# A change to a kernel

A Trainium2 kernel in raw Bass. Each change is traced through the code before it is run; then its result is given, and at the end why.

## The inputs

From the reference program:

~~~python
D_MODEL = 1024
BATCH = 1
SEQ = 512
DEPTH = 1
CTX_LEN = 256
GRID_W = 64
MIX_WIDTH = 2 * D_MODEL
SSD_DINNER = MIX_WIDTH // 2
SSD_HEADDIM = 64
SSD_HEADS = SSD_DINNER // SSD_HEADDIM
SSD_GROUPS = 2
SSD_STATE = 64
SSD_CHUNK = 128
SSD_CONV_CH = SSD_DINNER + 2 * SSD_GROUPS * SSD_STATE
GDN_WIDTH = MIX_WIDTH - SSD_DINNER
GDN_HEADDIM = 128
GDN_HEADS = GDN_WIDTH // GDN_HEADDIM
GDN_CHUNK = 64
GDN_CONV_CH = 3 * GDN_WIDTH
CONV_K = 5
N_DIR = 2
D_FF = 4 * D_MODEL
EPS = 1e-6
IN_SIZES = (SSD_DINNER, SSD_CONV_CH, N_DIR * SSD_HEADS, GDN_CONV_CH, GDN_WIDTH, N_DIR * GDN_HEADS, N_DIR * GDN_HEADS)
IN_DIM = sum(IN_SIZES)
_first_inputs = first_inputs
_narrow_inputs = first_inputs
DEPTH_2 = 2
MLA_HEADS = 8
QK_NOPE_DIM = 64
QK_ROPE_DIM = 32
V_HEAD_DIM = 64
Q_LORA_RANK = 384
KV_LORA_RANK = 256
ROPE_THETA = 10000.0
Q_BLOCK = 128
MLA_WIDTH = MLA_HEADS * V_HEAD_DIM
POOL_WINDOWS = (2, 4, 8, 16)
POOL_GROUP_DIM = 64
SG_HEADS = 4
SG_HEAD_DIM = 64
SG_CHUNK = 128
def setup_inputs(seed=0):
    out = dict(first_inputs(seed))
    for name, value in second_inputs(seed + 1).items():
        if name != "x":
            out[name + "_2"] = value
    return out
def setup_inputs(seed=0):
    import zlib
    import numpy as np
    out = dict(_drawn_inputs(seed))
    spreads = {}
    factors = {'ssd_D': 8.0,
     'mix_norm_2': 8.0,
     'q_norm_2': 8.0,
     'kv_norm_2': 8.0,
     'w_uq_2': 6.133,
     'pool_scale_2': 8.0,
     'sg_norm_2': 8.0,
     'b_s_2': 8.0,
     'ffn_norm_2': 7.516}
    for name, (base, spread) in spreads.items():
        noise = np.random.default_rng([zlib.crc32(name.encode()), seed]).standard_normal(out[name].shape)
        drawn = base * np.exp(spread * noise) if base else spread * noise
        out[name] = __import__('jax').numpy.asarray(drawn.astype(out[name].dtype))
    for name, factor in factors.items():
        out[name] = (out[name] * factor).astype(out[name].dtype)
    return out
~~~

## The kernel

This version passes the check below. Parts that the changes do not touch are left out, as marked.

~~~python
import numpy as np
from contextlib import ExitStack
import concourse.bass as bass
from concourse import mybir
F32, F32R, BF16, I32 = mybir.dt.float32, mybir.dt.float32r, mybir.dt.bfloat16, mybir.dt.int32
ACT = mybir.ActivationFunctionType
ALU = mybir.AluOpType
AX = mybir.AxisListType
P = 128
D = 1024
KB = D // P
CTX, LAT = 256, 512
TOK = CTX + LAT
CH = 128
NCH = TOK // CH
NCTX = CTX // CH
# ... lines 17 to 19 left out
NH = SH + GH
# ... lines 21 to 26 left out
CONVW = 2 + CTX + 2 + (LAT // ROW) * (ROW + 2)
# ... lines 28 to 78 left out
def layout(x, c, ctx, c_ctx, w_mod, b_mod, norm1_g, w_in, ssd_conv_w, ssd_conv_b, ssd_dt_bias, ssd_A_log,
# ... lines 80 to 83 left out
    def units(w, cols=None, k0=0, kc=None):
        w = np.asarray(w)
        w = w if cols is None else w[:, cols]
        kc = kc or w.shape[0] // P
        w = w[k0 * P:(k0 + kc) * P]
        return np.ascontiguousarray(w.reshape(kc, P, -1, P).transpose(2, 1, 0, 3).reshape(-1, P, kc * P))
    def col(v):
        return np.asarray(v).reshape(-1, P).T
    a = {}
    w_in = np.asarray(w_in)[0]
    oz, ox, odt, oq, og, oa, ob = np.cumsum([0, 1024, 1280, 32, 3072, 1024, 16]).tolist()
    r = np.arange
    cols = np.concatenate([oq + 1024 + r(2048), ox + r(1280), oq + r(1024)])
# ... lines 97 to 104 stand in the diff
    for j in range(4):
        stream[f"up{j}"] = units(np.asarray(w_mlp1)[0], 1024 * j + r(1024))
        stream[f"down{j}"] = units(np.asarray(w_mlp2)[0], k0=8 * j, kc=8)
    for l in range(2):
        w2 = np.asarray(w_in_2)[l]
        t1, t2 = 640 + r(16), 656 + r(16)
        cols = np.concatenate([r(640), 1184 + r(256), t1, t2, t2, t1, 672 + r(64), 672 + r(256), 928 + r(256)])
        stream[f"win{l}"] = units(w2, cols)
        cols = np.concatenate([np.concatenate([96 * h + 64 + r(16), 96 * h + 80 + r(16), 96 * h + 80 + r(16),
                                               96 * h + 64 + r(16), 96 * h + r(64)]) for h in range(MH)])
        def joined(w, n):
            return np.ascontiguousarray(w.reshape(-1, n, P, w.shape[2]).transpose(0, 2, 1, 3).reshape(-1, P, n * w.shape[2]))
        stream[f"uq{l}"] = joined(units(np.asarray(w_uq_2)[l], cols), 2)
        wk = np.asarray(w_ukv_2)[l]
        stream[f"uk{l}"] = joined(units(wk, np.concatenate([128 * h + r(64) for h in range(MH)])), 4)
        stream[f"uv{l}"] = joined(wk[:, np.concatenate([128 * h + 64 + r(64) for h in range(MH)])].reshape(2, P, 512), 2)
        stream[f"wo{l}"] = units(np.asarray(w_o_2)[l])
        g, u = units(np.asarray(w_gate_2)[l]), units(np.asarray(w_up_2)[l])
        gu = np.stack([g, u], 1).reshape(-1, P, 1024)
# ... lines 124 to 159 left out
class Need:
    def __init__(self, eng):
        self.eng, self.seen, self.per, self.i, self.off = eng, {}, None, None, {}
    def __call__(self, sem, k=1, lag=0):
        name = sem.name
        if self.per is not None and name in self.per:
            self.off[name] = self.off.get(name, 0) + k
            base = self.seen.get(name, 0) + self.off[name] - lag
            self.eng.wait_ge(sem, self.i * self.per[name] + base)
            return
        self.seen[name] = self.seen.get(name, 0) + k
        if self.seen[name] - lag > 0:
            self.eng.wait_ge(sem, self.seen[name] - lag)
    def skip(self, sem, k=1):
        d = self.off if self.per is not None and sem.name in self.per else self.seen
        d[sem.name] = d.get(sem.name, 0) + k
# ... lines 176 to 182 left out
def build_kernel(nc, a, out):
    ctx = ExitStack()
    with ctx:
        base = 16512
        tensors = {}
        def at(name, kb, shape, dt=F32):
            tensors[name] = nc.alloc_sbuf_tensor_at(name, [shape[0], int(np.prod(shape[1:]))], dt, offset=base + int(kb * 1024))
            return tensors[name]
        def v3(t, n):
            return t[:, :].rearrange("p (n t) -> p n t", n=n)
        def sem(name):
            return ctx.enter_context(nc.semaphore(name))
        bank = [ctx.enter_context(nc.psum_tensor(f"bank{i}", [P, 512], F32)) for i in range(8)]
# ... lines 196 to 204 left out
        modv = at("modv", 34.5, (P, 96))
        aff = at("aff", 35, (P, 48))
# ... lines 207 to 212 left out
        def vc(n, i=0, k=None):
            o, w = VOFF[n]
            return vec[:, o + i:o + i + (k or w - i)]
# ... lines 216 to 242 left out
        fq, rk, lrk, sk, fq2 = (at(n, kb, (P, w)) for n, kb, w in (
            ("fq", 35.28125, 32), ("rk", 35.40625, 48), ("lrk", 35.59375, 48), ("sk", 207.625, 48), ("fq2", 35.78125, 32)))
        xt = at("xt", 100, (P, KB * TOK))
        sq = [at(f"sq{s}", 124 + 3 * s, (P, TOK)) for s in range(2)]
# ... lines 247 to 256 stand in the diff
        wsmhi = at("wsmhi", 160, (P, 512), F32R)
        wsmlo = at("wsmlo", 162, (P, 512), F32R)
        xb, ab, ee = (at(n, 165 + 2 * i, (P, 288)) for i, n in enumerate(("xb", "ab", "ee")))
        ea = at("ea", 171, (P, 48))
        raw_loaded = [sem(f"raw_loaded{s}") for s in range(2)]
        hi_ready, lo_ready, unit_done, out_taken = (sem(n) for n in ("hi_ready", "lo_ready", "unit_done", "out_taken"))
        const_loaded, x_loaded, small_loaded = (sem(n) for n in ("const_loaded", "x_loaded", "small_loaded"))
        mod_loaded = [sem(f"mod_loaded{s}") for s in range(4)]
        c_loaded, c_ready, mod_summed, tap_ready = (
            sem(n) for n in ("c_loaded", "c_ready", "mod_summed", "tap_ready"))
        identr_ready, pads_ready = sem("identr_ready"), sem("pads_ready")
        sq_ready, sq_used, root_ready, scaled, hi_out, lo_out = (
            sem(n) for n in ("sq_ready", "sq_used", "root_ready", "scaled", "hi_out", "lo_out"))
        small_by_act, smallw_ready, small_full, small_act, gates_full = (
            sem(n) for n in ("small_by_act", "smallw_ready", "small_full", "small_act", "gates_full"))
# ... lines 272 to 278 stand in the diff
            sem(n) for n in ("eps_hi_ready", "eps_lo_ready", "norm_ln", "norm_rs", "ysum_full", "yn_ready"))
        yn_loaded = [sem(f"yn_loaded{s}") for s in range(2)]
        zg_dram = nc.dram_tensor("zg_scratch", (16, P, LAT), F32).ap()
        def has_ctx(u):
            return u < 25
        def conv_ops(u):
# ... lines 285 to 295 stand in the diff
            pe.wait_ge(hi_ready, u + 1)
            pe.wait_ge(lo_ready, u + 1)
            for s in range(kc):
# ... lines 299 to 341 left out
        C, DB0, S, KD, PM, DT0, DT1, VN, QE, QKD, VB = ([at(f"{n}{q}", kb + 2 * q, (P, 512)) for q in range(4)] for n, kb in (
            ("C", 0), ("DB", 8), ("S", 36), ("KD", 52), ("PM", 140), ("DU", 148), ("DT1", 156), ("VN", 164), ("QE", 172),
            ("QKD", 180), ("VB", 188)))
        DB1 = [at(f"DC{q}", kb, (P, 512)) for q, kb in enumerate((room(11), room(12), room(15), 28.25))]
# ... lines 346 to 356 left out
        (xw_ready, st_full, st_taken, sc_full, sc_copied, cp_full, cp_ready, l_full, l_ready,
# ... lines 358 to 361 left out
         e6t_full, d64_ready, dt64_ready, dt_ready, ktm_full, kd_ready, egb_full, qe_ready, ks_full,
         r_ready, dr_full, nv_ready, o_full, o_added, s_full, s_ready, xv_stored) = (sem(n) for n in scan_names)
# ... lines 364 to 373 stand in the diff
        y_dram = nc.dram_tensor("y_scratch", (P, KB * LAT), F32).ap()
        v_dram = nc.dram_tensor("v_scratch", (P, NCH * GH * GK), F32).ap()
        at_dram = nc.dram_tensor("at_scratch", (4 * NCH, P, 512), F32).ap()
        qk_dram = nc.dram_tensor("qk_scratch", (4 * (NCH - NCTX), P, 512), F32).ap()
# ... lines 378 to 383 left out
        def lat_pair(q, t):
            return (q % 2 * (NCH - NCTX) + GSEQ[q % 2][t] - NCTX) * 2 + q // 2
# ... lines 386 to 399 left out
        def row_part(x, n):
            a = slice(x * P + 64 * n, x * P + 64 * n + 64)
            src = (g if x < 4 else eg)[:, :].rearrange("p (d c x) -> p d c x", d=2, c=NCH)
            c, h = ((0, 4), (SH, NH)) if x == 0 else ((2, 6), (SH, NH)) if x in (1, 6) else ((2 + 2 * (x % 2), 4 + 2 * (x % 2)), (0, SH))
            src = src[:, :, c[0]:c[1], h[0]:h[1]]
# ... lines 405 to 409 left out
        def ex(ap, n):
            return ap.broadcast_to((P, n))
# ... lines 412 to 462 left out
        (q_ready, q_used, t_ready, t_hi, t_lo, back_loaded, xr_loaded, v_ready, tab_loaded,
# ... lines 464 to 467 left out
         fin_pool, out_stored) = (sem(n) for n in block_names)
# ... lines 469 to 495 left out
        for gr in range(6):
# ... lines 497 to 505 left out
            return 32 + 22 * l + 8 * j + i
        tiles = nc.Block()
# ... lines 508 to 523 stand in the diff
                    if not isinstance(u, int) or u >= 2:
                        sp_.wait_ge(hi_ready, u - 1)
                        sp_.wait_ge(lo_ready, u - 1)
                    src = a["s_" + job.name]
                    src = src[j] if isinstance(j, int) else src[bass.ds(j, 1)].rearrange("o p n -> (o p) n")
                    sp_.dma_start(raw[k][:, 0:job.kc * P], src).then_inc(raw_loaded[k], 16)
                if True:
# ... lines 531 to 536 stand in the diff
                            if m == 16:
# ... lines 538 to 544 stand in the diff
                    return
            stream(JOB["qkvx"])
            def zg_load(b):
# ... lines 548 to 551 left out
            def store_pair(i):
# ... lines 553 to 556 left out
                if c >= NCTX:
                    for d in range(2):
                        sp_.wait_ge(qk_ready, 2 * (i - 4) + d + 1)
                        sp_.dma_start(qk_dram[(d * (NCH - NCTX) + c - NCTX) * 2 + hg], QK1[d][:, :]).then_inc(qk_stored[d], 16)
# ... lines 561 to 624 left out
            def load_scores(t, q):
                if t > NCTX:
                    sp_.wait_ge(o_full, 4 * (t - NCTX - 1) + q + 1)
                elif q == 0:
                    sp_.wait_ge(r_ready, 4)
                sp_.dma_start(QKD[q][:, :], qk_dram[lat_pair(q, t)]).then_inc(qkd_loaded[q], 16)
# ... lines 631 to 636 left out
            def load_z(ci):
                src = zg_dram[KB:2 * KB, :, ci * P:(ci + 1) * P].rearrange("b p n -> p b n")
                sp_.dma_start(v3(zc[ci % 2], KB), src).then_inc(z_loaded[ci % 2], 16)
# ... lines 640 to 672 left out
            for q in range(4):
                c = GSEQ[q % 2][0]
                sp_.dma_start(VB[q][:, :], v_dram[:, c * D + 512 * (q // 2):c * D + 512 * (q // 2) + 512]).then_inc(vb_loaded[q], 16)
# ... lines 676 to 696 left out
            sp_.dma_start(v3(gate, KB), zg_dram[0:KB].rearrange("b p n -> p b n")).then_inc(back_loaded, 16)
            sp_.wait_ge(r_ready, 20)
            sp_.wait_ge(o_full, 16)
            sp_.dma_start(v3(xr, KB), a["xt"].rearrange("p (b t) -> p b t", b=KB)[:, :, CTX:TOK]).then_inc(xr_loaded, 16)
# ... lines 701 to 710 left out
        def _(pe):
# ... lines 712 to 736 left out
            def transposes(u):
                pe.wait_ge(sil_ready, conv_ops(u + 1))
                need(tm_taken, 2, lag=2)
                src = bf if u == 24 else sil
# ... lines 741 to 743 left out
            def cumulative_gates():
                need(small_act, 1)
                gav = ga[:, :].rearrange("p (c x) -> p c x", c=NCH)
                for d in range(2):
                    src, o = gav[:, :, d * NH:(d + 1) * NH], slice(d * 144, (d + 1) * 144)
# ... lines 749 to 752 left out
            def gate_transposes(xs, bk):
                for n, x in enumerate(xs):
# ... lines 755 to 765 left out
            def block_products(u, s):
# ... lines 767 to 772 left out
                for n, (w, x) in enumerate(((w_hi, hh), (w_hi, hl), (w_lo, hh))):
                    first, last = s == 0 and n == 0, s == KB - 1 and n == 2
                    if has_ctx(u):
# ... lines 776 to 787 stand in the diff
                    mm = block_products(u, s)
                mm.then_inc(unit_done, 1)
                if u == 2:
# ... lines 791 to 878 left out
            A, B = bank[0:4], bank[4:8]
# ... lines 880 to 1002 left out
            def gate_rows(t, q):
# ... lines 1004 to 1007 left out
                pe.matmul(B[q][:, :], rowcol((GSEQ[q % 2][t] - NCTX) * 4 + q % 2 * 2 + q // 2), grow[6][:, :], start=True, stop=True).then_inc(egb_full, 1)
            def state_read(t, q):
                if t >= NCTX:
                    pe.wait_ge(qe_ready, 4 * (t - NCTX) + q + 1)
# ... lines 1012 to 1018 left out
            def new_values(t, q):
# ... lines 1020 to 1022 left out
                else:
                    pe.wait_ge(vb_loaded[q], 16)
                    pe.wait_ge(kd_ready, q + 1)
# ... lines 1026 to 1032 stand in the diff
                    mm = pe.matmul(B[q][:, o], VN[q][:, o], QKD[q][:, o], start=False, stop=True)
                mm.then_inc(o_full, 1)
            def state_step(t, q):
                if t >= NCTX:
                    pe.wait_ge(o_added, 4 * (t - NCTX) + q + 1)
# ... lines 1038 to 1040 left out
            def square_sums(gr):
                pe.wait_ge(y_taken, 7 + gr)
                pe.wait_ge(q_ready, 7 + gr)
                for b in range(4):
                    o = 512 * gr + b * P
                    mm = pe.matmul(B[2 + gr][:, :], const("ones"), v3(xtm, NCH)[:, NCTX:NCH, o:o + P], start=(b == 0), stop=(b == 3))
# ... lines 1047 to 1114 left out
            for k, (b, e) in enumerate(WOUT):
# ... lines 1116 to 1121 left out
                for s in range(KB):
# ... lines 1123 to 1127 left out
                    hi, lo = ((yshi, yslo), (yghi, yglo))[e]
# ... lines 1129 to 1141 left out
            for l in range(2):
# ... lines 1143 to 1269 left out
                for j, (gu, dn) in enumerate(ffn_jobs(l)):
# ... lines 1271 to 1276 left out
                             (lambda s: (f_lo, f_lo_0 + f_gu(l, j, s) + 1)) if b == 0 else None)
            group_sum(5, accx, bank[7]).then_inc(gsum_full, 1)
        @block.scalar
# ... lines 1280 to 1287 stand in the diff
                if b >= 2:
                    act.wait_ge(sq_used, b - 1)
                act.activation(sq[b % 2][:, :], v3(xt, KB)[:, b, :], ACT.Square).then_inc(sq_ready, 1)
            act.wait_ge(sq_used, KB)
            for bk, lo, hi in ((bank[5], 0, CTX), (bank[4], CTX, TOK)):
                act.activation(root[:, lo:hi], bk[:, 0:hi - lo], ACT.Ln, bias=EPS, scale=1.0 / D).then_inc(root_ready, 1)
# ... lines 1294 to 1297 left out
            split_hi(act, 1, 1, KB)
            for b in range(KB):
                need(scaled, 2)
# ... lines 1301 to 1306 stand in the diff
            def silu(u):
                act.wait_ge(conv_done, u + 1)
# ... lines 1309 to 1319 left out
                if dst is not None:
                    act.activation(dst[:, 0:CTX], c[:, 0:CTX], ACT.Silu, bias=vc("convb", u, 1)).then_inc(sil_ready, 1)
# ... lines 1322 to 1324 left out
                act.activation(lat.rearrange("p (r c) -> p r c", r=8), rows(c, CTX + 2), ACT.Silu,
                               bias=vc("convb", u, 1)).then_inc(sil_ready, 1)
# ... lines 1327 to 1344 left out
            for u in range(job.n + 2):
                if u < job.n:
# ... lines 1347 to 1355 left out
                    lo = 0 if has_ctx(u) else CTX + 2
# ... lines 1357 to 1359 left out
                    act.activation(cacc[u % 2][:, lo:CONVW - 4], cbuf[u % 2][:, lo:CONVW - 4], ACT.Identity,
                                   scale=vc("convw", u * TAPS, 1)).then_inc(tap_ready, 1)
# ... lines 1362 to 1371 left out
                if u == 4:
                    act.activation(ea[:, :], vc("alog"), ACT.Exp).then_inc(act_done, 1)
                    need(small_dve)
                    act.activation(ee[:, :], ab[:, :], ACT.Exp, scale=-1.0).then_inc(act_done, 1)
                    act.wait_ge(act_done, 2)
# ... lines 1377 to 1379 left out
                if u == 6:
                    need(gates_full)
                    act.wait_ge(gp_ready, 1)
                    for t, src in ((eg, g), (er, bank[4]), (et, bank[5])):
                        act.activation(t[:, :], src[:, 0:288], ACT.Exp).then_inc(cum_taken, 1)
# ... lines 1385 to 1396 left out
                if u == 15:
                    act.wait_ge(gp_ready, 2)
                    for x in range(7):
                        src, dst = row_part(x, 0)
# ... lines 1401 to 1435 left out
            for b in range(16):
# ... lines 1437 to 1443 left out
                act.activation(stg[b % 2][:, :], bank[b % 2][:, :], ACT.Identity if b < GH else ACT.Silu).then_inc(out_taken, 1)
# ... lines 1445 to 1457 left out
            A, B = bank[0:4], bank[4:8]
            def corner(t, q, full):
                act.wait_ge(full, 4 * t + q + 1)
                src, dst = h4(A[q][:, :]), h4(PM[q][:, :])
                if full is p6_full:
                    r, c = (slice(64, 128), slice(0, 64)) if q % 2 == 0 else (slice(0, 64), slice(64, 128))
                    src, dst = src[r, :, c], dst[r, :, c]
                act.activation(dst, src, ACT.Identity, scale=-1.0).then_inc(pm_ready, 1)
            def load_corners(t, q):
                act.dma_start(C[q][:, :], at_dram[pair_of(q, t)]).then_inc(pre_loaded[q], 16)
            def first_inverse(ci, hp):
# ... lines 1469 to 1472 left out
                        corner(0, q, p5_full)
                if (ci, hp) == (3, 4):
# ... lines 1475 to 1481 stand in the diff
                need(sc_full)
                if ci:
# ... lines 1484 to 1507 left out
            def load_values(t, q):
# ... lines 1509 to 1513 left out
                act.dma_start(VB[q][:, :], v_dram[:, c * D + 512 * (q // 2):c * D + 512 * (q // 2) + 512]).then_inc(vb_loaded[q], 16)
            def root_ln(n, src, dst, scale):
                act.activation(dst[:, :], src[:, :], ACT.Ln, bias=EPS if n < 2 else 0.0, scale=scale).then_inc(norm_ln, 1)
# ... lines 1517 to 1542 left out
            for b in range(KB):
                if b % 4 == 0:
                    act.wait_ge(yn_loaded[b // 4], 16)
                act.activation(blk(yshi, b), blk(ynb[b // 4], b % 4), ACT.Identity, scale=vc("ssdn", b, 1)).then_inc(t_hi, 1)
            act.wait_ge(back_loaded, 16)
            for h in range(GH):
                act.activation(blk(gate, h), blk(gate, h), ACT.Silu).then_inc(gate_silu, 1)
            def square(key, src, acc, scale=1.0):
# ... lines 1551 to 1556 left out
                act.activation(sqr[n % 2][:, :], src, ACT.Square, scale=scale).then_inc(xsq_ready, 1)
            def gain(g, b):
                return fm[:, b:b + 1] if g == 1 else vc(("ffn0", "mixn1", "ffn1")[g - 2], b, 1)
            def stream_block(name, b):
                g = GROUP[name]
                act.wait_ge(taken, taken_0 + first_out[name] + b + 1)
                if 1 <= g <= 4:
                    act.activation(blk(ahi, b), blk(xr, b), ACT.Identity, scale=gain(g, b)).then_inc(a_hi, 1)
# ... lines 1565 to 1567 left out
            def group_rs(g):
                act.wait_ge(gsum_full, gsum_full_0 + g + 1)
                act.activation(lnb[:, :], bank[7][:, :], ACT.Ln, bias=EPS, scale=1.0 / D).then_inc(gln, 1)
# ... lines 1571 to 1607 left out
            for b in range(KB):
                act.wait_ge(tm_ready, tm_ready_0 + b + 1)
                act.activation(blk(ahi, b), tt[b % 2][:, :], ACT.Identity, bias=aff[:, 32 + b:33 + b]).then_inc(a_hi, 1)
# ... lines 1611 to 1627 left out
            for l in range(2):
# ... lines 1629 to 1633 left out
                for i in range(12):
                    split(job.u0 + i)
                    if i == 0:
                        group_rs(gr)
                        if l == 0:
                            act.wait_ge(ray_ready, ray_ready_0 + 1)
                            act.activation(lnb[:, :], tt[1][:, :], ACT.Ln, bias=EPS, scale=1.0 / D).then_inc(rb_ready, 1)
# ... lines 1641 to 1698 left out
                def pooled_hi(b):
                    act.wait_ge(pw_full, pw_full_0 + 2 * l + b + 1)
                    act.activation(blk(bhi, 4 + b), bank[7][:, :], ACT.Identity, scale=vc(f"psc{l}", b, 1)).then_inc(mix_hi, 1)
                for m in range(n_att):
# ... lines 1703 to 1705 left out
                    act.activation(eb[m % 3][:, :], bank[m % 3][:, :], ACT.Exp, bias=smal[:, m % 3:m % 3 + 1],
                                   accum_out=smal[:, 3 + m % 3:4 + m % 3]).then_inc(e_ready, 1)
# ... lines 1708 to 1719 left out
                for j, (gu, dn) in enumerate(ffn_jobs(l)):
                    for b in range(gu.n):
# ... lines 1722 to 1726 left out
                        if b % 2 == 0:
                            act.activation(rt[1][:, :], rt[0][:, :], ACT.Silu).then_inc(silu_ready, 1)
# ... lines 1729 to 1736 left out
        def _(dve):
            need = Need(dve)
            marked = [0]
            def after(ins):
# ... lines 1741 to 1789 stand in the diff
                        dve.scalar_tensor_tensor(out=tmp[b % 2][:, lo:hi], in0=xv[:, b, lo:hi], scalar=aff[:, 8 * m + b:8 * m + b + 1],
                                                 in1=rstd[:, lo:hi], op0=ALU.mult, op1=ALU.mult).then_inc(scaled, 1)
                if b >= 1:
                    c = b - 1
                    need(hi_out, 2)
                    dve.wait_ge(scaled, 2 * c + 2)
                    for lo, hi, m in ((0, CTX, 1), (CTX, TOK, 0)):
                        dve.scalar_tensor_tensor(out=hlo[:, c * TOK + lo:c * TOK + hi], in0=tmp[c % 2][:, lo:hi],
                                                 scalar=modv[:, 2 * c + m:2 * c + m + 1], in1=hhi[:, c * TOK + lo:c * TOK + hi].bitcast(F32),
                                                 op0=ALU.add, op1=ALU.subtract).then_inc(lo_out, 1)
# ... lines 1800 to 1802 left out
            def conv(u):
                dve.wait_ge(tap_ready, u + 1)
                lo = 0 if has_ctx(u) else CTX + 2
                acc, src = cacc[u % 2][:, lo:CONVW - 4], cbuf[u % 2]
                for k in range(1, TAPS):
                    x, w = src[:, lo + k:CONVW - 4 + k], vc("convw", u * TAPS + k, 1)
                    if k < TAPS - 1:
                        after(dve.scalar_tensor_tensor(out=acc, in0=x, scalar=w, in1=acc, op0=ALU.mult, op1=ALU.add))
                    else:
                        dve.scalar_tensor_tensor(out=acc, in0=x, scalar=w, in1=acc, op0=ALU.mult, op1=ALU.add).then_inc(conv_done, 1)
            for u in range(job.n):
# ... lines 1814 to 1833 left out
                if u == 14:
                    dve.wait_ge(rk_ready, 3)
                    dve.wait_ge(cum_taken, 3)
                    after(dve.tensor_copy(sk[:, :], bank[6][:, 288:336]))
# ... lines 1838 to 1842 left out
                    for d in range(2):
                        part = d4(ng)[:, d, :, 0:SH]
                        after(dve.tensor_tensor(part, part, lndt[:, :].rearrange("p (c x) -> p c x", c=NCH)[:, :, d * NH:d * NH + SH], ALU.add))
                        after(dve.tensor_tensor(d4(xw)[:, d], spc[:, :, d * NH:(d + 1) * NH], d4(er)[:, d], ALU.mult))
                        for n, (t, f, op) in enumerate(((g, key3(lrk), ALU.add), (ng, key3(lrk), ALU.add), (ng, bc8(lnbeta, d), ALU.add),
                                                        (eg, key3(rk), ALU.mult), (er, bc8(beta, d), ALU.mult), (er, key3(rk), ALU.mult))):
                            part = d4(t)[:, d, :, SH:NH]
                            ins = dve.tensor_tensor(part, part, f, op)
                            if n < 5 or d == 0:
                                after(ins)
                    ins.then_inc(gp_ready, 1)
                if u == 16:
                    dve.wait_ge(row_parts, 2)
                    dve.wait_ge(gp_ready, 2)
                    for x in range(7):
                        src, hi = row_part(x, 0)
# ... lines 1859 to 1865 stand in the diff
            def pair_masks(i):
                c, hg = i // 2, i % 2
# ... lines 1868 to 1874 left out
                if c >= NCTX:
# ... lines 1876 to 1898 left out
            def inverse_steps(n):
# ... lines 1900 to 1918 left out
                for s in (2 * m, 2 * m + 1):
                    if s < 31:
                        for ch in pair:
                            t, col, row, dst = eliminate(ch, s)
                            dve.wait_ge(inv_done[ch], 2 + 2 * s)
                            dve.tensor_tensor(t, col, row, ALU.mult).then_inc(inv_done[ch], 1)
                        for ch in pair:
                            t, col, row, dst = eliminate(ch, s)
# ... lines 1927 to 1941 left out
            def state_added(n):
# ... lines 1943 to 1950 left out
                for e in range(2):
                    o = (d * NCH + c) * 8 + 4 * e
                    ins = dve.tensor_tensor(h4(htmp[:, e * CTX:(e + 1) * CTX]), h4(slot(t - 1)[:, e]), scal4(etb[:, o:o + 4], 64), ALU.mult)
                after(ins)
                dve.tensor_tensor(slot(t), h4(htmp[:, :], 2), h4(bank[3][:, :], 2), ALU.add).then_inc(st_taken, 1)
# ... lines 1956 to 1982 left out
            dve.scalar_tensor_tensor(out=fq2[:, :].rearrange("p (h c) -> p h c", h=GH), in0=bank[4][:, 0:32].rearrange("p (h c) -> p h c", h=GH),
                                           scalar=EPS, in1=fq[:, :].rearrange("p (c h) -> p h c", c=4), op0=ALU.add, op1=ALU.mult).then_inc(fq_ready, 1)
            A, B = bank[0:4], bank[4:8]
# ... lines 1986 to 1998 left out
            def y_times_z(ci, gr):
# ... lines 2000 to 2003 left out
                dve.wait_ge(z_loaded[ci % 2], z_loaded_0 + 16 * (ci // 2 + 1))
# ... lines 2005 to 2008 left out
            def scaled_x(ci, gr):
# ... lines 2010 to 2014 left out
                dve.tensor_tensor(xd[gr][:, :].rearrange("p (h e) -> p h e", h=8),
                                  xtm[:, c * D + gr * 512:c * D + (gr + 1) * 512].rearrange("p (h e) -> p h e", h=8),
                                  scal4(vc("ssdD", 8 * gr, 8), 64), ALU.mult).then_inc(xd_ready, 1)
# ... lines 2018 to 2053 left out
            def gated_query(t, q):
                c = GSEQ[q % 2][t]
                qs = v3(qf, GH)[:, 4 * (q // 2):4 * (q // 2) + 4, (c - NCTX) * P:(c - NCTX + 1) * P]
                dve.wait_ge(egb_full, 4 * (t - NCTX) + q + 1)
                dve.tensor_tensor(h4(QE[q][:, :]), qs, h4(B[q][:, :]), ALU.mult).then_inc(qe_ready, 1)
            def right_side(t, q):
# ... lines 2060 to 2062 left out
                for j in range(4):
                    s, o = slice(j * P, (j + 1) * P), dcol(d, c, SH + 4 * (q // 2) + j)
                    ins = dve.scalar_tensor_tensor(out=VN[q][:, s], in0=B[q][:, s], scalar=neg_eg[:, o:o + 1], in1=VB[q][:, s],
                                                   op0=ALU.mult, op1=ALU.add)
                ins.then_inc(r_ready, 1)
            def output(t, q):
                c = GSEQ[q % 2][t]
                dst = v3(ofm, GH)[:, 4 * (q // 2):4 * (q // 2) + 4, (c - NCTX) * P:(c - NCTX + 1) * P]
                dve.wait_ge(o_full, 4 * (t - NCTX) + q + 1)
# ... lines 2072 to 2075 left out
                else:
                    dve.tensor_tensor(dst, dst, h4(B[q][:, :]), ALU.add).then_inc(o_added, 1)
            def state_step(t, q):
# ... lines 2079 to 2083 left out
                for j in range(4):
                    s, o = slice(j * P, (j + 1) * P), dcol(d, c, SH + 4 * (q // 2) + j)
                    ins = dve.scalar_tensor_tensor(out=S[q][:, s], in0=S[q][:, s], scalar=et[:, o:o + 1], in1=B[q][:, s],
# ... lines 2087 to 2144 left out
            def gain(g, b):
                return fm[:, b:b + 1] if g == 1 else vc(("ffn0", "mixn1", "ffn1")[g - 2], b, 1)
            def residual(name, b, u, scale=None, bk=None):
# ... lines 2148 to 2150 left out
                if scale is None:
                    dve.tensor_tensor(blk(xr, b), bk[:, :], blk(xr, b), ALU.add).then_inc(taken, 1)
                else:
                    dve.scalar_tensor_tensor(out=blk(xr, b), in0=bk[:, :], scalar=scale, in1=blk(xr, b), op0=ALU.mult,
                                             op1=ALU.add).then_inc(taken, 1)
# ... lines 2156 to 2182 left out
            for b in range(KB + 1):
# ... lines 2184 to 2188 left out
                if b:
                    c = b - 1
                    dve.wait_ge(a_hi, c + 1)
                    dve.scalar_tensor_tensor(out=blk(alo, c), in0=tt[c % 2][:, :], scalar=aff[:, 32 + c:33 + c],
                                             in1=blk(ahi, c).bitcast(F32), op0=ALU.add, op1=ALU.subtract).then_inc(a_lo, 1)
# ... lines 2194 to 2241 left out
            for l in range(2):
# ... lines 2243 to 2245 left out
                for i in range(12):
# ... lines 2247 to 2271 left out
                    if i == 7:
# ... lines 2273 to 2276 left out
                        dve.tensor_tensor(tt[0][32:64, :], rt[0][0:32, :], rt[1][0:32, :], ALU.add).then_inc(kr_ready, 1)
# ... lines 2278 to 2338 left out
                for j, (gu, dn) in enumerate(ffn_jobs(l)):
                    for b in range(gu.n):
# ... lines 2341 to 2345 left out
                        if b % 2 == 0:
# ... lines 2347 to 2350 left out
                            after(dve.tensor_tensor(tt[0][:, :], rt[1][:, :], rsx[:, :], ALU.mult))
# ... lines 2352 to 2356 left out
                    for b in range(KB):
                        residual(dn.name, b, dn.u0 + b)
                        if dn.name == "dn12":
                            dve.wait_ge(taken, taken_0 + first_out["dn12"] + b + 1)
                            ins = dve.tensor_scalar(blk(pf, b), blk(xr, b), vc("final2", b, 1), None, ALU.mult)
            ins.then_inc(fin_dve, 1)
            dve.wait_ge(grs_ready, 6)
            dve.wait_ge(fin_dve, fin_dve_0 + 1)
            for b in range(5):
                dve.tensor_tensor(blk(pf, b), blk(pf, b), rsx[:, :], ALU.mult).then_inc(fin_dve, 1)
# ... lines 2367 to 2373 stand in the diff
            def y_square(ci, gr):
                pool.wait_ge(y_taken, 2 * ci + gr + 1)
                o = (NCTX + ci) * D + 512 * gr
# ... lines 2377 to 2402 left out
            def add(key, acc):
# ... lines 2404 to 2407 left out
                pool.tensor_tensor(acc[:, :], acc[:, :], sqr[n % 2][:, :], ALU.add).then_inc(sq_added, 1)
# ... lines 2409 to 2419 left out
            for l in range(2):
# ... lines 2421 to 2430 left out
                pool.tensor_copy(kh[0:64, :].rearrange("p (h t) -> p h t", h=MH),
                                 tt[0][0:64, :].unsqueeze(1).broadcast_to((64, MH, LAT))).then_inc(kr_copied, 1)
# ... lines 2433 to 2462 left out
~~~

## The check

Each version is built for the chip and then run in the instruction-level simulator with its race detector on. The run must end, and the outputs must be finite and agree with the reference within bounds. A version can fail by a data race, a semaphore race, a deadlock, NaN or inf, wrong values, a read of memory that it has not written, or a refusal by the build. The simulator fills memory that was never written with NaN and refuses most reads of bytes that still belong to an earlier tile. The race detector takes semaphore waits and drains, with what follows from them, as order. Queue order serves between TensorE's matmuls and transposes, except in the row-tile case below; on another engine it does not order a compute instruction's write after an earlier compute instruction's read, whatever the distance. It also counts as data races, when nothing orders them, two engines on one PSUM bank and 32-partition quadrant, reads included; two matmuls from different row tiles of one tiling mode into one bank and quadrant; and two Pool instructions in which different Q7 cores both read or both write the same 16 partitions, the cores being counted from each operand's start partition. A wait on an engine's compute instruction covers its earlier compute instructions. Most reads of SBUF or PSUM bytes last written under another tensor's name are refused, padding included.

## Change 1, to the kernel above

~~~diff
--- before.py
+++ after.py
@@ -97,8 +97,10 @@
     stream = {"qkvx": units(w_in, cols), "zg": units(w_in, np.concatenate([og + r(1024), oz + r(1024)]))}
     small = np.concatenate([odt + r(16), oa + r(8), odt + 16 + r(16), oa + 8 + r(8), ob + r(16)])
     a["w_small"] = np.ascontiguousarray(w_in[:, small].reshape(KB, P, 64).transpose(1, 0, 2).reshape(P, KB * 64))
-    a["w_mod"] = np.ascontiguousarray(np.asarray(w_mod)[0].T.reshape(48, P, D))
-    a["c_rows"] = np.ascontiguousarray(np.broadcast_to(np.concatenate([np.asarray(c)[0], np.asarray(c_ctx)]), (P, 2 * D)))
+    a["w_mod0"] = units(np.asarray(w_mod)[0], r(2048))
+    a["w_mod"] = np.ascontiguousarray(np.asarray(w_mod)[0].T.reshape(48, P, D)[16:])
+    a["c_cols"] = np.ascontiguousarray(np.stack([col(np.asarray(c)[0]), col(c_ctx)], 2).reshape(P, 2 * KB))
+    a["c_rows"] = np.ascontiguousarray(np.broadcast_to(np.asarray(c)[0], (P, D)))
     wo = np.asarray(w_out)[0]
     halves = [units(wo, k0=8 * i, kc=8) for i in range(2)]
     stream["wout"] = np.stack([halves[e][b] for b, e in WOUT])
@@ -247,10 +249,11 @@
         rstd = at("rstd", 130, (P, TOK))
         root = at("root", 133, (P, TOK))
         tmp = [at(f"tmp{s}", 136 + 3 * s, (P, TOK)) for s in range(2)]
-        modw = at("modw", 36, (P, 16 * D))
-        junk = [at(f"junk{s}", 164 + 4 * s, (P, D)) for s in range(3)]
+        MODKB = (188, 84, 142, 150, 164, 172, 180, 196), (192, 88, 146, 154, 168, 176, 184, 203)
+        modw = [at(f"modw{n}{b}", kb, (P, D)) for n, kbs in enumerate(MODKB) for b, kb in enumerate(kbs)]
+        c_cols = at("c_cols", 35.28125, (P, 2 * KB))
         macc = at("macc", 33.625, (P, 96))
-        c_rows = at("c_rows", 188, (P, 2 * D))
+        c_rows = at("c_rows", 188, (P, D))
         smf = at("smf", 180, (64, TOK))
         late_modw = [at(f"late_modw{s}", 124 + 4 * s, (P, 1024)) for s in range(4)]
         wsm = at("wsm", 158, (P, 512))
@@ -272,7 +275,8 @@
         cb_ready, conv_done, sil_ready, tm_full, tm_taken = (
             sem(n) for n in ("cb_ready", "conv_done", "sil_ready", "tm_full", "tm_taken"))
         pool_done = sem("pool_done")
-        dve_done, act_done, fq_ready = sem("dve_done"), sem("act_done"), sem("fq_ready")
+        dve_done, act_done, mod_full = sem("dve_done"), sem("act_done"), sem("mod_full")
+        fq_ready, fq_ready_0 = mod_full, KB
         zg_stored = [sem(f"zg_stored{s}") for s in range(2)]
         small_dve, small_ln = sem("small_dve"), sem("small_ln")
         eps_hi_ready, eps_lo_ready, norm_ln, norm_rs, ysum_full, yn_ready = (
@@ -285,11 +289,8 @@
             return sum(2 if has_ctx(w) else 1 for w in range(u))
         def late_mods(u):
             return range(16 + (u - 2) * 3 // 2, min(48, 16 + (u - 1) * 3 // 2)) if 2 <= u < 24 else ()
-        EARLY = ((0, 2), (2, 6), (6, 11), (11, 16))
-        def early_group(m):
-            return [m < hi for lo, hi in EARLY].index(True)
         def late_loaded(m):
-            return 16 * ((m - 16) // 4 + 2)
+            return 32 + 16 * ((m - 16) // 4 + 1)
         def rows(t, off=0):
             return t[:, off:off + 8 * 66].rearrange("p (r c) -> p r c", r=8)[:, :, 0:ROW]
         def pe_products(pe, need, u, k, out, rhi, rlo, kc, cols, start=True, stop=True, each=None):
@@ -364,10 +365,11 @@
         inv_done = [sem(f"inv_done{x}") for x in range(3)]
         xd_ready = sem("xd_ready")
         gate_silu, gate_silu_0 = tap_ready, 34
-        z_loaded, z_loaded_0 = mod_loaded[0:2], 144
+        z_loaded, z_loaded_0 = mod_loaded[0:2], 160
         pre_loaded = [sem(f"pre_loaded{q}") for q in range(4)]
         vb_loaded = [sem(f"vb_loaded{q}") for q in range(4)]
         qkd_loaded = [sem(f"qkd_loaded{q}") for q in range(4)]
+        pair_loaded, qkd_loaded_0 = mod_loaded + qkd_loaded, 32
         at_stored = [sem(f"at_stored{s}") for s in range(4)]
         qk_stored = [sem(f"qk_stored{s}") for s in range(2)]
         ub_loaded = [sem(f"ub_loaded{x}") for x in range(3)]
@@ -508,16 +510,14 @@
         block = ctx.enter_context(tiles)
         @block.sync
         def _(sp_):
-            sp_.dma_start(c_rows[:, :], a["c_rows"]).then_inc(c_loaded, 16)
+            sp_.dma_start(c_cols[:, :], a["c_cols"]).then_inc(c_loaded, 16)
             sp_.dma_start(vec[:, :], a["vec"]).then_inc(const_loaded, 16)
-            def early_mods(gr):
-                lo, hi = EARLY[gr]
-                sp_.dma_start(v3(modw, 16)[:, lo:hi], a["w_mod"][lo:hi].rearrange("u p n -> p u n")).then_inc(mod_loaded[gr], 16)
-            for gr in range(3):
-                early_mods(gr)
             sp_.dma_start(cf[:, :], a["cf"]).then_inc(const_loaded, 16)
             sp_.dma_start(xt[:, :], a["xt"]).then_inc(x_loaded, 16)
-            early_mods(3)
+            def mod_pair(b):
+                for m in (b, KB + b):
+                    sp_.dma_start(modw[m][:, :], a["w_mod0"][m]).then_inc(pair_loaded[b], 16)
+            mod_pair(0)
             def stream(job):
                 def load(j, k):
                     u = j + job.u0
@@ -531,6 +531,10 @@
                     for j in range(job.n):
                         load(j, j % 2)
                         if j == 1:
+                            for b in range(1, KB):
+                                mod_pair(b)
+                            sp_.wait_ge(mod_full, 1)
+                            sp_.dma_start(c_rows[:, :], a["c_rows"]).then_inc(c_loaded, 16)
                             sp_.dma_start(wsm[:, :], a["w_small"]).then_inc(small_loaded, 16)
                             sp_.dma_start(cb[:, :], a["cb"]).then_inc(small_loaded, 16)
                         for m in late_mods(j):
@@ -538,7 +542,7 @@
                                 sp_.wait_ge(lo_out, 2 * KB)
                             elif m >= 20:
                                 sp_.wait_ge(mod_summed, m - 19)
-                            sp_.dma_start(late_modw[m % 4][:, :], a["w_mod"][m]).then_inc(mod_loaded[m % 4], 16)
+                            sp_.dma_start(late_modw[m % 4][:, :], a["w_mod"][m - 16]).then_inc(mod_loaded[m % 4], 16)
                         if j == 22:
                             sp_.wait_ge(tm_taken, 2 * GH)
                             sp_.dma_start(v_dram, vt[:, :]).then_inc(v_stored, 16)
@@ -776,12 +780,25 @@
                         pe.matmul(cx, w, x[:, s, 0:CTX], start=first, stop=last)
                     mm = pe.matmul(lat, w, x[:, s, CTX:TOK], start=first, stop=last)
                 return mm
+            def mod_columns(b):
+                if b == 0:
+                    pe.wait_ge(c_ready, 1)
+                pe.wait_ge(pair_loaded[b], 32)
+                for m in (b, KB + b):
+                    for s in range(KB):
+                        mm = pe.matmul(bank[6 + b % 2][:, 2 * m:2 * m + 2], modw[m][:, s * P:(s + 1) * P], c_cols[:, 2 * s:2 * s + 2],
+                                       start=s == 0, stop=s == KB - 1)
+                mm.then_inc(mod_full, 1)
+            mod_columns(0)
+            mod_columns(1)
             for s in range(KB):
                 pe.wait_ge(lo_out, 2 * (s + 1))
                 for u in range(2):
                     mm = block_products(u, s)
                     if s == KB - 1:
                         mm.then_inc(unit_done, 1)
+                if s + 2 < KB:
+                    mod_columns(s + 2)
             for u in range(2, job.n):
                 pe.wait_ge(cb_ready, conv_ops(u - 1))
                 for s in range(KB):
@@ -1026,7 +1043,7 @@
                 four(B[q], DT[t % 2][q], VN[q] if t else VB[q]).then_inc(dr_full, 1)
             def output(t, q):
                 pe.wait_ge(nv_ready, 4 * t + q + 1)
-                pe.wait_ge(qkd_loaded[q], 16 * (t - NCTX + 1))
+                pe.wait_ge(qkd_loaded[q], qkd_loaded_0 + 16 * (t - NCTX + 1))
                 for j in range(4):
                     o = slice(j * P, (j + 1) * P)
                     pe.matmul(B[q][:, o], S[q][:, o], QE[q][:, o], start=True, stop=False)
@@ -1280,8 +1297,7 @@
         def _(act):
             need = Need(act)
             act.wait_ge(c_loaded, 16)
-            for v in range(2):
-                act.activation(c_rows[:, v * D:(v + 1) * D], c_rows[:, v * D:(v + 1) * D], ACT.Silu).then_inc(c_ready, 1)
+            act.activation(c_cols[:, :], c_cols[:, :], ACT.Silu).then_inc(c_ready, 1)
             need(const_loaded, 32)
             need(x_loaded, 16)
             for b in range(KB):
@@ -1301,6 +1317,8 @@
                 for lo, hi, m in ((0, CTX, 1), (CTX, TOK, 0)):
                     act.activation(hhi[:, b * TOK + lo:b * TOK + hi], tmp[b % 2][:, lo:hi], ACT.Identity,
                                    bias=modv[:, 2 * b + m:2 * b + m + 1]).then_inc(hi_out, 1)
+            act.wait_ge(c_loaded, 32)
+            act.activation(c_rows[:, :], c_rows[:, :], ACT.Silu).then_inc(c_ready, 1)
             need(small_loaded, 32)
             act.activation(wsmhi[:, :], wsm[:, :], ACT.Identity).then_inc(small_by_act, 1)
             need(pads_ready)
@@ -1475,7 +1493,7 @@
                     for q in range(4):
                         corner(0, q, p6_full)
                         load_corners(1, q)
-            act.wait_ge(fq_ready, 1)
+            act.wait_ge(fq_ready, fq_ready_0 + 1)
             act.activation(gparts[:, 0:32], fq2[:, :], ACT.Identity).then_inc(eps_hi_ready, 1)
             for ci in range(4):
                 c = NCTX + ci
@@ -1741,49 +1759,36 @@
                 marked[0] += 1
                 ins.then_inc(dve_done, 1)
                 dve.wait_ge(dve_done, marked[0])
-            n_dve = 0
-            for m in range(16):
-                dve.wait_ge(mod_loaded[early_group(m)], 16)
-                for v in range(2):
-                    dve.wait_ge(c_ready, v + 1)
-                    if n_dve >= 3:
-                        dve.wait_ge(dve_done, n_dve - 2)
-                    dve.scalar_tensor_tensor(out=junk[n_dve % 3][:, :], in0=modw[:, m * D:(m + 1) * D], scalar=1.0,
-                                             in1=c_rows[:, v * D:(v + 1) * D], op0=ALU.mult, op1=ALU.mult,
-                                             accum_out=macc[:, 2 * m + v:2 * m + v + 1]).then_inc(dve_done, 1)
-                    n_dve += 1
-                    marked[0] += 1
             need(const_loaded, 32)
             dve.tensor_copy(rowsel[:, :], vc("rowm"))
             dve.tensor_copy(identr[:, :], const("ident")).then_inc(identr_ready, 1)
             def late_sum(m):
+                if m == 16:
+                    dve.wait_ge(c_ready, 2)
                 dve.wait_ge(mod_loaded[m % 4], late_loaded(m))
                 dve.scalar_tensor_tensor(out=late_modw[m % 4][:, :], in0=late_modw[m % 4][:, :], scalar=1.0, in1=c_rows[:, 0:D],
                                          op0=ALU.mult, op1=ALU.mult, accum_out=macc[:, 2 * m:2 * m + 1]).then_inc(mod_summed, 1)
-            def modulation(lo, hi):
-                if lo:
-                    dve.wait_ge(mod_summed, hi - lo)
-                else:
-                    dve.wait_ge(dve_done, marked[0])
-                nv = 2 if lo == 0 else 1
-                after(dve.tensor_tensor(modv[:, 2 * lo:2 * hi].rearrange("p (u m) -> p u m", m=2)[:, :, 0:nv],
-                                        macc[:, 2 * lo:2 * hi].rearrange("p (u m) -> p u m", m=2)[:, :, 0:nv],
-                                        vc("b_mod", lo, hi - lo).unsqueeze(2).broadcast_to((P, hi - lo, nv)), ALU.add))
-                mv = modv[:, :].rearrange("p (c b m) -> p c b m", c=6, m=2)
-                gains = ((mv[:, 1, :, 0], "norm1"), (mv[:, 1, :, 1], "norm1"), (mv[:, 4, :, 0], "norm2"))
-                for n in (0, 1) if lo == 0 else (2,):
-                    src, gain = gains[n]
-                    after(dve.scalar_tensor_tensor(out=aff[:, 8 * n:8 * n + 8], in0=src, scalar=1.0, in1=vc(gain), op0=ALU.add, op1=ALU.mult))
-                if lo:
-                    for n, c in enumerate((2, 3, 5)):
-                        after(dve.tensor_copy(aff[:, 24 + 8 * n:32 + 8 * n], mv[:, c, :, 0]))
+            mv = modv[:, :].rearrange("p (c b m) -> p c b m", c=6, m=2)
+            def first_modulation(b):
+                dve.wait_ge(mod_full, b + 1)
+                after(dve.tensor_tensor(mv[:, 0:2, b], bank[6 + b % 2][:, 0:32].rearrange("p (c b m) -> p c b m", c=2, m=2)[:, :, b],
+                                        vc("b_mod", 0, 16).rearrange("p (c b) -> p c b", c=2)[:, :, b:b + 1].broadcast_to((P, 2, 2)), ALU.add))
+                after(dve.scalar_tensor_tensor(out=aff[:, 0:16].rearrange("p (n b) -> p n b", n=2)[:, :, b], in0=mv[:, 1, b], scalar=1.0,
+                                               in1=ex(vc("norm1", b, 1), 2), op0=ALU.add, op1=ALU.mult))
+            def late_modulation():
+                dve.wait_ge(mod_summed, 32)
+                after(dve.tensor_tensor(mv[:, 2:6, :, 0], macc[:, 32:96].rearrange("p (c b m) -> p c b m", c=4, m=2)[:, :, :, 0],
+                                        vc("b_mod", 16, 32).rearrange("p (c b) -> p c b", c=4), ALU.add))
+                after(dve.scalar_tensor_tensor(out=aff[:, 16:24], in0=mv[:, 4, :, 0], scalar=1.0, in1=vc("norm2"), op0=ALU.add, op1=ALU.mult))
+                for n, c in enumerate((2, 3, 5)):
+                    after(dve.tensor_copy(aff[:, 24 + 8 * n:32 + 8 * n], mv[:, c, :, 0]))
             split_lo(dve, 0, 0, KB)
-            modulation(0, 16)
             split_lo(dve, 1, 1, KB)
             dve.wait_ge(root_ready, 3)
             xv = v3(xt, KB)
             for b in range(KB + 1):
                 if b < KB:
+                    first_modulation(b)
                     for lo, hi, m in ((0, CTX, 1), (CTX, TOK, 0)):
                         if b >= 2:
                             dve.wait_ge(lo_out, 2 * (b - 1))
@@ -1859,7 +1864,7 @@
                         ins = dve.tensor_tensor(row_part(x, 1)[1], src, hi.bitcast(F32), ALU.subtract)
                     ins.then_inc(gates_ready, 1)
                 if u == 28:
-                    modulation(16, 48)
+                    late_modulation()
                 conv(u)
                 for m in late_mods(u):
                     late_sum(m)
@@ -2367,7 +2372,7 @@
         @block.gpsimd
         def _(pool):
             need = Need(pool)
-            pool.wait_ge(scaled, 1)
+            pool.wait_ge(mod_full, KB)
             for s in range(2):
                 m = pool.memset(cbuf[s][:, :], 0.0)
             m.then_inc(pads_ready, 1)
~~~

### Trace

1. Hunks in order.
- `layout`: `w_mod` keeps units 16..47. New: `w_mod0` (16 units), `c_cols` (P,16), a one-vector `c_rows`.
- Buffers: the 64 KiB `modw` and `junk` go. Sixteen 4 KiB `modw{n}{b}` tiles, 64-byte `c_cols` and a 4 KiB `c_rows` arrive.
- Semaphores: `mod_full` is new, with `fq_ready` as its alias at base 8. `EARLY` goes; `late_loaded` becomes 32+16k; `z_loaded_0` is 160; `pair_loaded = mod_loaded + qkd_loaded`; `qkd_loaded_0` is 32.
- SP: `c_cols` first, pair 0, pairs 1..7 at `j == 1`, then `c_rows` after `mod_full` 1. Late index becomes `m - 16`.
- PE: `mod_columns` in banks 6 and 7, and a new base in the `qkd_loaded` wait.
- ACT: Silu on `c_cols`, later on `c_rows`; the `fq_ready` wait is 9.
- DVE: early sums go; `first_modulation(b)` and `late_modulation` arrive.
- Pool: waits on `mod_full` 8.

2. Host data. `units` gives unit m, element [p, s*128+n] = w[s*128+p, m*128+n]. `modw[m][:, s*P:(s+1)*P]` is therefore K by M as `lhsT`. `col(v)` puts v[s*128+p] at [p,s], and the stack makes column 2s+v. The sum over s is w.T @ c for both vectors, into PSUM columns 2m and 2m+1. The old concatenation shows `c_ctx` to be 1-D, so shapes agree. Late m=16 reads index 0 of the cut array and m=47 reads 31; that closes.

3. Addresses. Tiles (KB): 188-196, 84-92, 142-150, 150-158, 164-172, 172-180, 180-188, 196-200 and 203-207. The printed neighbours `tmp` (136-142), `wsm`/`wsmhi`/`wsmlo` (158-164) and `sk` (207.625) are clear, and the sixteen tiles are mutually disjoint. The top is 16512+207*1024 = 228480 bytes, below 229376. `c_cols` is 35.28125-35.34375: clear of `aff`, which ends at 35.1875, and shared only with the later `fq`. The tiles overlap `xb`, `ab`, `ee`, `ea`, `smf` and `c_rows` in time. Some tenants at 84-92, 142-158 and 196-207 are in left-out lines.

4. Can `c_rows` (188) overwrite `modw[0]` too soon? SP waits `mod_full` 1, whose increment sits on the last matmul of `mod_columns(0)`. That instruction follows all reads of modw[0] and modw[8], and the wait covers earlier PE work. Closed. `c_loaded`: the second DMA follows `mod_full` 1, which follows `c_ready` 1, which follows ACT's `c_loaded` 16. So 16 and 32 are unambiguous.

5. Can `xb`/`ab`/`ee`/`smf` writers, or `cbuf`'s memset, hit a live tile? The memset waits `mod_full` 8, after every PE read. The small results follow `small_full`, for which PE works at `u == 2`, and unit consumers follow `unit_done`, given at s=7. `mod_columns(7)` is issued at s=5. TensorE matmuls complete in program order according to the Trainium skill's tensor-engine page, so those signals cover the reads. The old Pool wait on `scaled` 1 is implied by the new one: `mod_columns(7)` follows `lo_out` 12.

6. `pair_loaded` counts. Each slot gets two DMAs, 32, and PE waits the full 32. Late m=16 adds on mod_loaded[0]: 48 = 32+16*1. Each slot takes eight late tiles, giving 32+128=160 = `z_loaded_0`. Could a late increment meet PE's 32 wait? m=16 waits `lo_out` 16, which needs `first_modulation(7)`, hence `mod_full` 8 and every pair wait passed. m=17..19 follow it on SP. For slots 4..7, `load_scores` first adds after scan work, and PE waits 32+16(t-NCTX+1): 48 for the first. Other uses of `qkd_loaded`, if any, are left out.

7. `mod_full` as `fq_ready`. PE gives eight and DVE the ninth, much later; ACT waits 9. Pool's 8 and DVE's b+1 cannot be met by DVE's late increment, because DVE itself passes `mod_full` 8 beforehand. SP's 1 is met only by PE. Closed.

8. Deadlock. SP issues `c_cols`, `cf`, `xt`, pair 0, raw units 0 and 1, and pairs 1..7 without a wait on the new chain, then waits `mod_full` 1. PE needs ACT's `c_ready` 1, given first on ACT, and pair 0. `mod_columns(1)` needs pair 1, issued before SP's wait. DVE at b needs `mod_full` b+1. For b=2 this is issued after `block_products` at s=0, which needs `lo_out` 2. DVE gives `lo_out` 2 in iteration 1, after `first_modulation(1)`, which needs only the second prologue call. For b=7: s=5, `lo_out` 12, given in iteration 6. No cycle. ACT's `c_loaded` 32 comes after its `hi_out` loop, and `late_sum(16)` waits `c_ready` 2 only at u=2.

9. PSUM. Is bank 6 rewritten while DVE reads it? `mod_columns(s+2)` follows PE's wait for `lo_out` 2(s+1), which DVE gives in iteration s+1. There `first_modulation(s)` is already complete through `after`. For s=0: b=2 writes bank 6 after b=0 was read. For s=5: b=7 writes bank 7 after b=5 was read. At the start, DVE reads bank 6 while PE writes bank 7. Banks differ, so no conflict is found.

10. Accumulation flags. Each m runs s=0..7 unbroken, with `start` at s==0. By the skill's PSUM page, `first_mm` clears bank bits but not data, so the finished columns of other m survive. Groups open in `block_products` would suffer only if units 0 and 1 used banks 6 or 7. Their bank choice is in the left-out lines 767-772. The norm sums are in 4 and 5, which `mod_columns` does not touch.

11. DVE shapes. `bank[...][:, 0:32]` viewed as c,b,m at b is (P,2,2), columns 2b, 2b+1, 16+2b and 17+2b, exactly the four just written. The bias broadcasts from (P,2,1), and the output `mv[:, 0:2, b]` is (P,2,2). `aff` viewed n,b at b gives columns b and 8+b, for m=0 and 1, as read through `aff[:, 8*m+b]`. One PSUM input, fp32 output to SBUF: legal. `ex` is defined before the blocks.

12. Is `modv`/`aff` raced? DVE waits `dve_done` after each write, and its scalar reads follow. ACT reads modv columns 2b+m after `need(scaled, 2)`. Writes for b+1 touch other columns.

13. Removed early sums. `marked` now starts at 0 and `after` is its own counter, consistent on DVE. Other engines' use of `dve_done`, if any, is not printed. `late_modulation` waits `mod_summed` 32 and reads only even macc columns 32..94, all written by `late_sum`. Rows c=2..5 and gain c=4 match the old code.

14. `c_cols` is activated in place after its load. PE reads it after `c_ready` 1, while ACT's later write goes to `c_rows` under its own name. `late_sum(16)` reads `c_rows` after `c_ready` 2.

15. Weighing. No printed line yields a fault. The riskiest access is DVE's read of banks 6/7 beside continuing PE writes, closed by `bank[6 + b % 2]` for `mod_columns(1)` and by `pe.wait_ge(lo_out, 2 * (s + 1))` before `mod_columns(s + 2)`. Remaining risk is in hidden tenants of the tile addresses and hidden banks or semaphore users. The forecast is that the version passes.

Verdict before the run: it passes the check (chance of passing: 80 in 100).

### Result

The version passed the check. It also gave the right result on a Trainium2 chip.

## Why change 1 passed

A near version failed with a data race:

~~~text
PsumBankConflict: PSUM bank conflict (core 0): DVE READ(bank6) and the earlier PE WRITE(bank6) both use PSUM bank 6, partitions 0-31, and nothing orders them: the earlier instruction is PE instruction #44 and engine DVE is only synchronized with PE instructions through #32.
Prior Instruction I-1659 :  PE Matmult out=[dt.float32@bank6_set+18:[[512, 128], [1, 2]]] in=[dt.float32@c_cols_118_set+6:[[16, 128], [1, 2]], dt.float32@modw11_111_set+384:[[1024, 128], [1, 128]]] start_tensor_calc=False stop_tensor_calc=False tile_size=(128, 128) tile_position=(0, 0) 
[cut]
~~~

From that version to this one:

~~~diff
--- before.py
+++ after.py
@@ -787,5 +787,5 @@
                 for m in (b, KB + b):
                     for s in range(KB):
-                        mm = pe.matmul(bank[6][:, 2 * m:2 * m + 2], modw[m][:, s * P:(s + 1) * P], c_cols[:, 2 * s:2 * s + 2],
+                        mm = pe.matmul(bank[6 + b % 2][:, 2 * m:2 * m + 2], modw[m][:, s * P:(s + 1) * P], c_cols[:, 2 * s:2 * s + 2],
                                        start=s == 0, stop=s == KB - 1)
                 mm.then_inc(mod_full, 1)
@@ -1772,5 +1772,5 @@
             def first_modulation(b):
                 dve.wait_ge(mod_full, b + 1)
-                after(dve.tensor_tensor(mv[:, 0:2, b], bank[6][:, 0:32].rearrange("p (c b m) -> p c b m", c=2, m=2)[:, :, b],
+                after(dve.tensor_tensor(mv[:, 0:2, b], bank[6 + b % 2][:, 0:32].rearrange("p (c b m) -> p c b m", c=2, m=2)[:, :, b],
                                         vc("b_mod", 0, 16).rearrange("p (c b) -> p c b", c=2)[:, :, b:b + 1].broadcast_to((P, 2, 2)), ALU.add))
                 after(dve.scalar_tensor_tensor(out=aff[:, 0:16].rearrange("p (n b) -> p n b", n=2)[:, :, b], in0=mv[:, 1, b], scalar=1.0,
~~~

The riskiest place is PSUM: PE writes the modulation columns of later blocks while DVE still reads those of an earlier one. `mod_columns(0)` and `mod_columns(1)` are issued back to back, and DVE's `dve.wait_ge(mod_full, b + 1)` at b=0 orders it only after the first of them. The choice `bank[6 + b % 2]` puts b=1 in bank 7, so bank 6 is free for DVE's read. Bank 6 is next written by `mod_columns(2)`, which follows `pe.wait_ge(lo_out, 2 * (s + 1))` at s=0; DVE gives those increments after `first_modulation(0)` has completed through `after`. In general block s+2 returns to a bank only after block s was read.

The near version kept every block in bank 6. Its message names a PE write at `bank6_set+18` from modw11, which in `modw{n}{b}` is n=1, b=1, so m=9 with column 2m=18 (s=3, by the offsets +384 and +6), against a DVE read of bank 6. PE instruction #44 was not covered by DVE's synchronization through #32. The step from #32 to #44 is twelve instructions, as many as the eight matmuls of m=1 and the first four of m=9, so #32 is the last matmul of `mod_columns(0)`. That is what `dve.wait_ge(mod_full, b + 1)` covers at b=0, so the read is that of `first_modulation(0)`, although the DVE instruction itself is not printed. The rule, in the message and on the PSUM page, is that two engines on one bank and quadrant need order even at different columns; by alternating banks, the two differing lines keep `mod_columns(1)` out of the bank that `first_modulation(0)` reads, so this pair needs none.

The trace in hindsight. The forecast was right. Step 9 decided it: for s=0 block 2 returns to bank 6 after block 0 was read, and at the start PE's block 1 is in bank 7. The near version's message confirms that this was the exposed place. Steps 3, 6, 10, 13 and 15 left open hidden address tenants, other `qkd_loaded` and `dve_done` users, and the banks of units 0 and 1, all in left-out lines; the pass settles these for the simulator, and the right result on the chip agrees.

To carry over. When PE results move into PSUM and another engine reads them block by block while PE goes on, check that the next block's bank differs from the one being read, and that a wait orders the read before PE returns to it.
